# Adaptively modulated trunk block: gated convolution module, MLP, and final normalisation

A Trainium2 kernel in raw Bass, and a series of changes to it. Each change is traced through the code, then its result is given.

The kernel holds 512 tokens as 16 chunks of 128 features and runs modulated normalisation, a gated depthwise convolution module, an MLP built from paired block products, and a closing normalisation. SyncE streams weight units into `raw`; ScalarE copies a high part into `whi`, and VectorE or GpSimd subtracts it to leave the low part in `wlo`. TensorE accumulates high-by-high, high-by-low and low-by-high products in the eight PSUM banks, and also sums squares over partitions. Nothing is scheduled automatically: each engine runs its own program, and counted semaphores such as `whi_done`, `hlo_done`, `unit_done`, `s_lo` and `x2_done` order every producer before its readers and every reader before the next overwrite.

## The kernel

This version passes the check below. Parts that the changes do not touch are left out, as marked.

~~~python
from contextlib import ExitStack
import numpy as np
import concourse.bass as bass
from concourse import mybir
F32 = mybir.dt.float32
F32R = mybir.dt.float32r
ALU = mybir.AluOpType
ACT = mybir.ActivationFunctionType
ET = mybir.EngineType
P = 128
D = 2048
T = 512
KC = D // P
FF = 4 * D
BLK = 8
NBLK = FF // P // BLK
TAPS = 31
BEGIN = (29, 28)
SIDE = (30, 27, 26, 25, 24, 23)
SIDE_LAST = 5
PE_TAPS = 11
EPS = 1e-6
TILES = 16
U = TILES * P
RAW = 4
WS = 2
# ... lines 27 to 29 left out
ROW = 2 * T
A0, A1, B0, B1, C0, C1 = 0, 8, 32, 40, 48, 56
LO_POOL = B0 + 2
M_G1, M_SC2, M_SH2, M_G2 = 2 * KC, 3 * KC, 4 * KC, 5 * KC
ADA = 6 * KC
ADA_LN = 1
ADA_B0, ADA_B1, ADA_C0 = (0, 0, 1, 1, 3, 3, 3, 3), (1, 2, 3, 3, 3, 3, 3, 2), (3, 2, 2, 2, 2, 2, 0, 0)
ADA_B = 2 * KC
ADA_C = ADA_B + ADA_LN + sum(ADA_B0) + sum(ADA_B1)
G2_LATE = ADA_C + sum(ADA_C0)
SH2_EARLY = ADA_C - M_SH2
QUARTERS = D // T
PAIRS = 7
GATES = (2, 2, 2, 2, 2, 3, 3)
SUB = 4
NSUB = FF // P // SUB
HALF = U // 2
RING = 4
PROD = 7
FORM = SUB // 2 * (T // 2)
SLOTS_U = 2 * 2
LAST_PAIR = 2 * NSUB - 3
LAST_SLOTS = 2 * PROD + (LAST_PAIR - 1) * (SLOTS_U + PROD)
LATE = 14
HALVES = 24
SIDE_AT = {0: 1, 2: 2, 3: 3, 5: 4, 6: 5, 8: 6, 9: 7, 11: 8, 12: 9, 14: 10, 15: 11, 17: 12, 19: 13, 21: 14}
SQUARE_AT = {1: 0, 4: 1, 5: 2, 7: 3, 8: 4, 10: 5, 11: 6, 13: 7, 14: 8, 16: 9, 17: 10, 19: 11, 20: 12, 22: 13}
GLU_AT = {1: (4, 6), 2: (5, 14), 3: (6, 22), 5: (7, 3), 6: (8, 10), 7: (9, 16), 8: (10, 22), 10: (11, 8),
          11: (12, 15), 12: (13, 20)}
FIN_POOL = 11
SMALL_G1 = 2 * KC + 5 + 2
PARAMS = [("ada_b", ADA), ("norm1_g", KC), ("norm2_g", KC), ("final_g", KC), ("b_in", 2 * KC), ("b_dw", KC),
          ("ln_g", KC), ("ln_b", KC), ("b_out", KC), ("w_dw", KC * TAPS)]
COL, _n = {}, 0
for _name, _w in PARAMS:
    COL[_name] = _n
    _n += _w
NPAR = _n
def trunk_kernel(nc, xT, c, w, ada, par, out):
    x_d = xT.rearrange("(k p) t -> p k t", p=P)
    out_d = out.rearrange("(k p) t -> p k t", p=P)
    with ExitStack() as ctx:
        def sb(name, shape, dt=F32, scope=ctx):
            wide = int(np.prod(shape[1:])) % T == 0
            return scope.enter_context(nc.sbuf_tensor(name, shape, dt, align_bytes=ROW if wide else 32))
        def sem(name):
            return ctx.enter_context(nc.semaphore(name))
# ... lines 77 to 118 left out
        ps = ctx.enter_context(nc.psum_tensor("ps", [P, 8, T], F32))
        mu = ssum
        diags = adar[:, 1, 0:PE_TAPS * P]
        side_sum = (pacc[:], tb)
        products = (ta, ssum, rstd[:], adar[:, 0, 0:T], adar[:, 0, T:2 * T])
        scaled0, h32 = (ta, ssum), (tb, sq)
        x_squares = (sig, pacc, tb, sq)
        scaled, normed, silus = (ta, s1), (tb, s2), (sq, pacc, sig)
        normed2 = (ta, s1, tb, s2)
        late_squares = (pacc, sig)
        x1_squares = (sq, sig)
        hid = quad
        sums = (rstd[:], pr[:, COL["b_in"]:COL["b_in"] + FORM], csq[:])
        def f(ap):
            return ap.bitcast(F32)
        def ch(buf, k, lo=0, n=T):
            return buf[:, bass.ds(k * T + lo, n)]
        def col(name, k, n=1):
            return pr[:, bass.ds(COL[name] + k, n)]
# ... lines 138 to 206 left out
        x2_done = sem("x2_done")
        x2sq_done = sem("x2sq_done")
        ss2_done = sem("ss2_done")
        fg_done = sem("fg_done")
        fin_dve = sem("fin_dve")
        fin_pool = sem("fin_pool")
        block = ctx.enter_context(nc.Block())
        def loop(eng, n0, n1):
            return nc.Fori(n0, n1, engines=(eng,))
        def ada_share(n, j):
            return (j + 1) * n // 8 - j * n // 8
        def by_two(q):
            return q < A1 or B0 + 2 <= q
        def raw_slot(q):
            return raw[:, q % 2 if by_two(q) else q % RAW, :]
        def wait_raw(eng, q, off=0):
            if q < A1:
                eng.wait_ge(w0_in[q % 2], 16 * (q // 2 + 1))
            elif by_two(q):
                eng.wait_ge(w1_in[q % 2], 16 * ((q - B0 - 2) // 2 + 1))
            else:
                eng.wait_ge(raw_in[q % RAW], 16 * ((q - A1) // RAW + 1) + (16 // RAW) * off)
        def slot0(a):
            n = a % 8 if a < ADA0_DEEP else a % 4
            return (adar, raw, ada_h, ada_l)[n // 2][:, n if n < 4 else n % 2, :]
        def home(a):
            return a % 4 if a < ADA_B else (a + 2) % 4
        def ada_slot(a):
            if a < ADA_B:
                return slot0(a)
            return adar[:, home(a), :] if home(a) < 2 else raw[:, home(a), :]
        def wait_ada(eng, a):
# ... lines 239 to 243 left out
        def gate_at(g, i):
            x = g - 2
            return KC * (x // PAIRS) + sum(GATES[:x % PAIRS]) + i
        def gates_in(g):
            return GATES[(g - 2) % PAIRS]
        def shifts_until(k):
            return next(j + 1 for j in range(8) if k < SH2_EARLY + sum(ADA_C0[:j + 1]))
        def adds_until(c):
            return (len(SIDE) - 1) * c
        SIDE_ADDS = adds_until(KC - 1) + SIDE_LAST - 1
        def half_at(g):
            return PROD * g if g < 2 else 2 * PROD + (SLOTS_U + PROD) * (g - 2)
        def unit_at(g, v, h):
            return half_at(g) + 2 * v + h
        def prod_at(g, i):
            return half_at(g) + (SLOTS_U if g >= 2 else 0) + i
        def ring(buf, n):
            return buf[:, n % RING // 2, n % 2 * HALF:(n % 2 + 1) * HALF]
        def set_slot(g):
            return 2 if g in (0, LAST_PAIR + 1) else 0
        def quarter(g, n):
            s = set_slot(g)
            pair = raw[:, s:s + 2, :].rearrange("p a (b c n) -> p (a b) c n", b=2, c=4)
            return pair[:, :, n, :]
        def quarter_tiles(g, n):
            return quarter(g, n).rearrange("p u (j n) -> p u j n", j=2)
        def product_ring(buf, n):
            return ring(buf, n).rearrange("p (j u n) -> p u j n", j=2, u=4)
        def form(buf, i, j=None, tt=None):
            if j is None:
                return buf[:, i * FORM:(i + 1) * FORM].rearrange("p (j t) -> p j t", j=2)
            return buf[:, bass.ds(i * FORM + j * (T // 2) + tt * P, P)]
        def corner_of(r, c):
            return hid[:, 2 * c * T:2 * (c + 1) * T].rearrange("p (j t) -> p j t", j=2)[:, :, r * T // 2:(r + 1) * T // 2]
        def total(p, n, lo=0, size=2 * T):
            return xb[:, bass.ds(p * KC * T // 2 + n * 2 * T + lo, size)]
        def sum_of(s, n):
            return sums[(0, 1, 0 if s else 2, 1 if s else 0)[n]].rearrange("p (j t) -> p j t", j=2)
        def parked(v):
            return xb[:, KC * T // 2 + v * T:KC * T // 2 + (v + 1) * T]
        OPERAND = (0, 3, 0, 3, 1, 2, 1)
        TERMS = (None, None, 1, 3, None, 2, 4)
        FORM_ORDER = ((0, 1, 2, 3, 4, 5, 6), (0, 2, 3, 1, 4, 5, 6))
        @block.sync
        def _(sp):
            def load_unit(q, off=0):
                sp.wait_ge(wlo_done, q - RAW + 1 + off)
                sp.dma_start(raw[:, q % RAW:q % RAW + 1, :], w[:, bass.ds(q + off, 1), :]
                             ).then_inc(raw_in[q % RAW], 16)
            def load_unit0(q):
                if q >= 2:
                    sp.wait_ge(wlo_done, q - 1)
                sp.dma_start(raw[:, q % 2:q % 2 + 1, :], w[:, q:q + 1, :]).then_inc(w0_in[q % 2], 16)
            def load_ada0(a):
                if a >= 8:
                    sp.wait_ge(ada_used, a - 7 if a < ADA0_DEEP + 4 else a - ADA0_SLOTS + 1)
                n = a % 8 if a < ADA0_DEEP else a % 4
                sp.dma_start(slot0(a), ada[:, a, :]).then_inc(ada0_in[n], 16)
            def load_x(i):
                sp.dma_start(xb[:, 4 * i * T:4 * (i + 1) * T].rearrange("p (k t) -> p k t", t=T),
                             x_d[:, 4 * i:4 * i + 4, :]).then_inc(x_in[i], 16)
# ... lines 305 to 314 left out
            load_unit0(0)
            load_ada0(4)
            load_unit0(1)
            for a in range(5, 8):
                load_ada0(a)
            for q in range(2, A1):
                load_unit0(q)
                for a in range(4 * q, 4 * q + 4):
                    load_ada0(a)
            sp.dma_start(pr[:, COL["w_dw"]:NPAR], par[:, COL["w_dw"]:NPAR]).then_inc(taps_in, 16)
            for q in (A1, A1 + 1):
                sp.wait_ge(wlo_done, q - 1)
                sp.dma_start(raw[:, q % RAW:q % RAW + 1, :], w[:, q:q + 1, :]).then_inc(raw_in[q % RAW], 16)
            sp.wait_ge(ada_used, ADA0)
            with loop(ET.SP, 0, 5) as i:
                for q in range(RAW):
                    load_unit(A1 + 2 + q, 4 * i)
            for q, unit in ((B0 - 2, B0 - 1), (B0 - 1, B0 - 2), (B0, B0), (B0 + 1, B0 + 1)):
                sp.wait_ge(wlo_done, q - RAW + 1)
                sp.dma_start(raw[:, q % RAW:q % RAW + 1, :], w[:, unit:unit + 1, :]).then_inc(raw_in[q % RAW], 16)
            def x_again(g):
                sp.wait_ge(hf_ready, KC + 4 * g + 4)
                sp.dma_start(xb[:, 4 * g * T:4 * (g + 1) * T].rearrange("p (k t) -> p k t", t=T),
                             x_d[:, 4 * g:4 * g + 4, :]).then_inc(xr_in[g], 16)
            def load_unit_b(q):
                sp.wait_ge(wlo_done, q - 1)
                sp.dma_start(raw[:, q % 2:q % 2 + 1, :], w[:, q:q + 1, :]).then_inc(w1_in[q % 2], 16)
            def load_ada_b(a):
                if a < ADA_B + 2:
                    sp.wait_ge(wlo_done, B0 - 1 + a - ADA_B)
                elif a == ADA_B + 2:
                    sp.wait_ge(side_add, SIDE_ADDS)
# ... lines 347 to 379 left out
            def load_set(g):
                s, p = g // 2, g % 2
                first = C0 + 2 * BLK * (s // 2) + BLK + 4 * p
                for u in range(4):
                    row = raw[:, set_slot(g) + u // 2, u % 2 * HALF:(u % 2 + 1) * HALF]
                    sp.dma_start(row.rearrange("p (c n) -> p c n", c=2),
                                 w[:, first + u, :].rearrange("p (c n) -> p c n", c=2)[:, :, s % 2 * SUB * P:(s % 2 + 1) * SUB * P]
                                 ).then_inc(pset_in[g % 2], 16)
# ... lines 388 to 412 left out
            def load_gate(n):
                if n % KC == 0:
                    if n:
                        sp.wait_ge(gate_used, n)
                    else:
                        sp.wait_ge(form_lo, 2)
                    q = n // KC
                    sp.dma_start(csq[:], c[q * T:(q + 1) * T].partition_broadcast(P)).then_inc(csq_in, 16)
                if n:
                    sp.wait_ge(gate_used, n)
                else:
                    sp.wait_ge(ada_used, G2_LATE)
                sp.dma_start(adaq[:], ada[:, M_G2 + n % KC, n // KC * T:(n // KC + 1) * T]).then_inc(adaq_in, 16)
            load_units(2)
            sp.wait_ge(s_lo, prod_at(1, PROD - 1) + 1)
# ... lines 428 to 441 left out
                        sp.dma_start(xf[:, 4 * i * T:4 * (i + 1) * T].rearrange("p (k t) -> p k t", t=T),
                                     out_d[:, 4 * i:4 * i + 4, :]).then_inc(x1_back, 16)
                sp.wait_ge(s_lo, prod_at(g, PROD - 1) + 1)
                load_set(g + 1 if g < LAST_PAIR else g + 2)
                if g < LAST_PAIR:
                    load_gate(gate_at(g + 1, 0))
            stores = [(fin_dve, 0, 1), (fin_dve, 1, 1), (fin_dve, 2, 1), (fin_dve, 3, 1), (fin_pool, FIN_POOL, 1),
                      (fin_dve, 4, 1), (fin_pool, FIN_POOL + 1, 1), (fin_dve, 5, 2), (fin_pool, FIN_POOL + 2, 1),
                      (fin_dve, 7, 2), (fin_pool, FIN_POOL + 3, 1), (fin_dve, 9, FIN_POOL - 9),
                      (fin_pool, FIN_POOL + 4, KC - FIN_POOL - 4)]
            for done, n, m in stores:
                sp.wait_ge(done, n + m - (FIN_POOL if done is fin_pool else 0))
                sp.dma_start(out_d[:, n:n + m, :], xf[:, n * T:(n + m) * T].rearrange("p (k t) -> p k t", t=T)
                             ).then_inc(out_done, 16)
            sp.wait_ge(out_done, 16 * len(stores))
        @block.tensor
        def _(pe):
            def high(bank, slot, tile, x, first):
                return pe.matmul(ps[:, bank, :], whi[:, slot, tile * P:(tile + 1) * P], x, start=first, stop=False,
                                 skip_group_check=True)
            def low(bank, slot, tile, x, last):
                return pe.matmul(ps[:, bank, :], wlo[:, slot, tile * P:(tile + 1) * P], x, start=False, stop=last,
                                 skip_group_check=True)
            def outer_unit(q, s, h0, i=None):
                i, first = (0, s == 0) if i is None else (i, False)
                pe.wait_ge(whi_done, 2 * i + (q + s + 1))
                for kk in range(2):
                    k = 4 * i + (2 * s + kk)
                    pe.wait_ge(hhi_done, k + (h0 + 1))
                    for o in range(8):
                        high(o, s, 8 * kk + o, ch(hhi, k), first and kk == 0)
                    pe.wait_ge(hlo_done, k + (h0 + 1))
                    for o in range(8):
                        high(o, s, 8 * kk + o, ch(hlo, k), False)
                    if kk == 0:
                        pe.wait_ge(wlo_done, 2 * i + (q + s + 1))
                    for o in range(8):
                        last = low(o, s, 8 * kk + o, ch(hhi, k), False)
                last.then_inc(unit_done, 1)
            def outer_units(q, h0, order=range(8)):
                for s in range(2):
# ... lines 483 to 486 left out
                outer_unit(q, 0, h0, 3)
                pe.wait_ge(wlo_done, q + 8)
                pe.wait_ge(hlo_done, h0 + KC)
                for n, o in enumerate(order):
                    for kk in range(2):
                        k = KC - 2 + kk
                        high(o, 1, 8 * kk + o, ch(hhi, k), False)
                        high(o, 1, 8 * kk + o, ch(hlo, k), False)
                        last = low(o, 1, 8 * kk + o, ch(hhi, k), kk == 1)
                    last.then_inc(bank_done if n < 7 else unit_done, 1)
            def outer_units_first(q):
                for s in range(2):
                    outer_unit(q, s, 0)
                with loop(ET.PE, 1, 3) as i:
                    for s in range(2):
                        outer_unit(q, s, 0, i)
                outer_unit(q, 0, 0, 3)
                pe.wait_ge(whi_done, q + 8)
                pe.wait_ge(hhi_done, KC - 1)
                for o in range(8):
                    high(o, 1, o, ch(hhi, KC - 2), False)
                pe.wait_ge(hlo_done, KC - 1)
                for o in range(8):
                    high(o, 1, o, ch(hlo, KC - 2), False)
                pe.wait_ge(wlo_half, 1)
                pe.wait_ge(ada_used, ADA0)
                for o in range(8):
                    low(o, 1, o, ch(hhi, KC - 2), False)
                pe.wait_ge(hhi_done, KC)
                for o in range(3):
                    high(o, 1, 8 + o, ch(hhi, KC - 1), False)
                pe.wait_ge(hlo_done, KC)
                pe.wait_ge(wlo_done, q + 8)
                for o in range(8):
                    if o >= 3:
                        high(o, 1, 8 + o, ch(hhi, KC - 1), False)
                    high(o, 1, 8 + o, ch(hlo, KC - 1), False)
                    last = low(o, 1, 8 + o, ch(hhi, KC - 1), True)
                    last.then_inc(bank_done if o < 7 else unit_done, 1)
            def inner_unit(slot, bank, q, off=0):
                pe.wait_ge(whi_done, off + (q + 1))
                for k in range(KC):
                    high(bank, slot, k, ch(hhi, k), k == 0)
                    high(bank, slot, k, ch(hlo, k), False)
                pe.wait_ge(wlo_done, off + (q + 1))
                for k in range(KC):
                    last = low(bank, slot, k, ch(hhi, k), k == KC - 1)
                last.then_inc(unit_done, 1)
            def token_sums(bank, col0, src, start):
                for j in range(T // P):
                    last = pe.matmul(ps[:, bank, col0 + j:col0 + j + 1], src[:, j * P:(j + 1) * P], ones[:],
                                     start=start and j == 0, stop=False, skip_group_check=True)
                return last
            def keep_busy(n, bank, seen=None):
                if seen is not None:
                    pe.wait_ge(whi_done, seen)
                for _ in range(n):
                    pe.matmul(ps[:, bank, :], whi[:, 0, 0:P], whi[:, 0, 0:T], start=True, stop=True,
                              skip_group_check=True)
            def full_sum(bank, src, start):
                return pe.matmul(ps[:, bank, :], ones[:].to_broadcast([P, P]), src, start=start, stop=False,
                                 skip_group_check=True)
            def spread(bank, col0):
                for j in range(T // P):
                    last = pe.matmul(ps[:, bank, j * P:(j + 1) * P], st[:, col0 + j:col0 + j + 1].to_broadcast([P, P]),
                                     ident[:], start=j == 0, stop=False, skip_group_check=True)
                last.then_inc(spread_done, 1)
# ... lines 554 to 703 left out
                    for r in range(2):
                        for tt in range(2):
                            tile = total(m // 4, (3 - c if r else c), tt * T + m % 4 * P, P)
                            last = pe.matmul(ps[:, bank, (2 * r + tt) * P:(2 * r + tt + 1) * P], tile, ident[:],
                                             start=False, stop=False, skip_group_check=True)
                    last.then_inc(n_done, 1)
            pe.wait_ge(ss2_done, KC - 1)
            token_sums(0, 0, ssum, True)
            keep_busy(3, 3)
            pe.wait_ge(x2sq_done, KC)
            token_sums(0, 0, ta, False).then_inc(stat_done, 1)
            keep_busy(3, 3)
            pe.wait_ge(root_done, 4)
            spread(1, 8)
            spread(2, 8)
        @block.scalar
        def _(act):
            def split_hi(q, off=0):
                wait_raw(act, q, off)
                if q >= WS:
                    act.wait_ge(unit_done, q - WS + 1 + off)
                act.activation(whi[:, q % WS, :], raw_slot(q), ACT.Copy).then_inc(whi_done, 1)
            def preload(func):
                act.wait_ge(ones_set, 1)
                act.activation(dump[:], ones[:], func).then_inc(warm, 1)
            def root(n, bank):
                act.wait_ge(stat_done, n)
                if n == 1:
                    act.wait_ge(eps_set, 1)
                act.activation(st[:, 4:8], ps[:, bank, 0:4], ACT.Sqrt, scale=1.0 / D, bias=eps[:]).then_inc(var_done, 1)
            def copy_rstd(n, bank):
                act.wait_ge(spread_done, n)
                act.activation(rstd[:], ps[:, bank, :], ACT.Copy).then_inc(rstd_done, 1)
            def h_hi(k, n, src):
                act.wait_ge(hf_ready, n + 1)
                act.activation(ch(hhi, k), src[:], ACT.Copy).then_inc(hhi_done, 1)
            def c_silu(n):
                act.wait_ge(c_spread, n + 1)
                act.activation(csb[:, n * T:(n + 1) * T], ps[:, n, :], ACT.Silu).then_inc(cs_ready, 1)
# ... lines 743 to 755 left out
            act.wait_ge(xsq_used, KC // 2)
            act.activation(ta[0:1, :], ps[0:1, 6, :], ACT.Copy).then_inc(row_copied, 1)
            root(1, 5)
            split_hi(0)
            def scale_shift(k):
                act.wait_ge(ada_used, 2 * k + 1)
                act.activation(modb[:, 2 * k:2 * k + 1], mod[:, 2 * k:2 * k + 1], ACT.Identity,
                               scale=col("norm1_g", k), bias=b1p[:, k:k + 1]).then_inc(small, 1)
                act.wait_ge(ada_used, 2 * k + 2)
                act.activation(modb[:, 2 * k + 1:2 * k + 2], mod[:, 2 * k + 1:2 * k + 2], ACT.Identity,
                               bias=col("ada_b", 2 * k + 1)).then_inc(small, 1)
            def h_first(k):
                act.wait_ge(small, 2 * k + 5)
                act.wait_ge(scaled_done, k + 1)
                if k >= 2:
                    act.wait_ge(hlo_done, k - 1)
                act.activation(h32[k % 2][:], scaled0[k % 2][:], ACT.Identity, scale=modb[:, 2 * k:2 * k + 1],
                               bias=modb[:, 2 * k + 1:2 * k + 2]).then_inc(hf_ready, 1)
                h_hi(k, k, h32[k % 2])
            act.wait_ge(par_in, 16)
            act.wait_ge(small, 3)
            for k in range(KC):
                scale_shift(k)
                h_first(k)
                if k == 0:
                    copy_rstd(1, 7)
                if k == KC - 1:
                    preload(ACT.Sigmoid)
                if k % 2:
                    split_hi((k + 1) // 2)
            def sigmoid(c, bank, n):
                act.wait_ge(glu_done, n)
                act.activation(sig[:], ps[:, bank, :], ACT.Sigmoid, bias=col("b_in", c + KC)).then_inc(sig_done, 1)
            def c_square(c):
                act.wait_ge(conv_done, c + 1)
# ... lines 791 to 794 left out
            def tap(out, c, j, **kw):
                back = TAPS - 1 - j
                return act.activation(out[:, back:T], ch(xb, c, 0, T - back), scale=col("w_dw", c * TAPS + j), **kw)
            def begin_sums(c):
# ... lines 799 to 803 left out
                for n, j in enumerate(BEGIN):
                    tap(ps[:, 4 + 2 * n + c % 2, :], c, j, func=ACT.Copy).then_inc(acc_set, 1)
            def side_products(c):
                act.wait_ge(glu_done, c + 1)
                if c >= 2:
                    act.wait_ge(conv_done, c - 1)
                if c:
                    act.wait_ge(side_add, adds_until(c))
                tap(side_sum[c % 2], c, SIDE[0], func=ACT.Identity, bias=col("b_dw", c)).then_inc(side_mul, 1)
                for out, j in zip(products, SIDE[1:SIDE_LAST if c == KC - 1 else None]):
                    tap(out, c, j, func=ACT.Copy).then_inc(side_mul, 1)
            def diagonals(j0, j1):
                for j in range(j0, j1):
# ... lines 817 to 830 left out
            for i in range(HALVES):
                q, c = A1 + i, 4 + i // 2
                if i % 2 and c < KC - 1:
                    act.wait_ge(unit_done, q + 1)
                    sigmoid(c, 2 * (c % 2) + 1, c)
                if i < HALVES - 1:
# ... lines 837 to 852 left out
            split_hi(B0 + 1)
            preload(ACT.Sqrt)
            c_square(KC - 1)
            act.wait_ge(ln_var, 1)
            act.activation(st[:, 8:12], st[:, 4:8], ACT.Sqrt).then_inc(root_done, 1)
            act.wait_ge(spread_done, 2)
            act.activation(mu[:], ps[:, 4, :], ACT.Copy, scale=1.0 / D).then_inc(rstd_done, 1)
            preload(ACT.Silu)
            def z_hi(k):
                act.wait_ge(ac, k + 1)
                act.activation(ch(hhi, k), silus[k % 3][:], ACT.Copy).then_inc(hhi_done, 1)
            def z(k):
                if k == 1:
                    z_hi(0)
                if k < KC:
                    act.wait_ge(hf_ready, KC + k + 1)
                    if k >= 3:
                        act.wait_ge(hlo_done, KC + k - 2)
# ... lines 871 to 881 left out
            def bias_x(n):
                act.wait_ge(xr_in[n // 4], 16)
                act.activation(ch(xb, n), ch(xb, n), ACT.Identity, bias=g1b[:, n:n + 1]).then_inc(x1_biased, 1)
            def x1_square(n):
                act.wait_ge(x1_done, n + 1)
                if n >= 2:
                    act.wait_ge(ss1_done, n - 1)
                act.activation(x1_squares[n % 2][:], ch(xb, n), ACT.Square).then_inc(x1sq_done, 1)
            act.wait_ge(small, SMALL_G1 - 2)
# ... lines 891 to 1003 left out
            for g in range(2, LAST_PAIR + 1):
# ... lines 1005 to 1008 left out
                if (g - 2) % PAIRS == 0:
                    act.wait_ge(csq_in, 16 * ((g - 2) // PAIRS + 1))
                    act.activation(csq[:], csq[:], ACT.Silu).then_inc(csq_ready, 1)
                for v in range(2):
                    slot_hi(n + 2 * v + RING)
# ... lines 1014 to 1021 left out
                if g == LAST_PAIR:
                    for k in range(SUB):
                        act.wait_ge(hid_done, SUB * (NSUB - 2) + k + 1)
                        act.activation(ch(fhi, k), ch(hid, k), ACT.Copy).then_inc(late_hi, 1)
                for i in range(PROD):
                    slot_hi(prod_at(g, i) + RING)
            for m in range(BLK):
# ... lines 1029 to 1031 left out
                for n in (2 * m, 2 * m + 1):
                    act.wait_ge(x2_done, n + 1)
                    if n >= 2:
                        act.wait_ge(ss2_done, n - 1)
                    act.activation((ta if n % 2 else sq)[:], ch(xf, n), ACT.Square).then_inc(x2sq_done, 1)
                    act.wait_ge(x2sq_done, n + 1)
                    act.activation(ch(xf, n), ch(xf, n), ACT.Copy, scale=col("final_g", n)).then_inc(fg_done, 1)
            root(3, 0)
            copy_rstd(6, 2)
        @block.vector
        def _(dve):
            steps, n_shift = [0], [0]
            def chain(ins):
                steps[0] += 1
                ins.then_inc(dv, 1)
                dve.wait_ge(dv, steps[0])
            dve.memset(ones[:], 1.0).then_inc(ones_set, 1)
            dve.memset(eps[:], EPS).then_inc(eps_set, 1)
            def inverse(n):
                dve.wait_ge(var_done, n)
                dve.reciprocal(st[:, 8:12], st[:, 4:8]).then_inc(root_done, 1)
            def ada_reduce(a):
                wait_ada(dve, a)
                s = ada_slot(a)
                dve.scalar_tensor_tensor(s, s, 1.0, csb[:], ALU.mult, ALU.mult,
                                         accum_out=mod[:, a:a + 1]).then_inc(ada_used, 1)
            def lo_part(k, n, src):
                dve.wait_ge(hhi_done, n + 1)
                dve.tensor_tensor(ch(hlo, k), src[:], f(ch(hhi, k)), ALU.subtract).then_inc(hlo_done, 1)
            def scale_x(k):
                if k >= 2:
                    dve.wait_ge(hf_ready, k - 1)
                if k == 0:
                    dve.wait_ge(spread_done, 1)
                if k == 1:
                    dve.wait_ge(rstd_done, 1)
                dve.tensor_tensor(scaled0[k % 2][:], ch(xb, k), rstd[:] if k else ps[:, 7, :], ALU.mult
                                  ).then_inc(scaled_done, 1)
            def split_lo(q, off=0):
                dve.wait_ge(whi_done, q + 1 + off)
                dve.tensor_tensor(wlo[:, q % WS, :], raw_slot(q), f(whi[:, q % WS, :]), ALU.subtract
                                  ).then_inc(wlo_done, 1)
            def add_squares(n, done, seen, src=sq):
                dve.wait_ge(seen, n + 1)
                if n == 0:
                    dve.tensor_copy(ssum[:], src[:]).then_inc(done, 1)
                else:
                    dve.wait_ge(done, n)
                    dve.tensor_tensor(ssum[:], ssum[:], src[:], ALU.add).then_inc(done, 1)
            for i in range(KC // 2):
                one, two = x_squares[2 * i % 4], x_squares[2 * i % 4 + 1]
# ... lines 1083 to 1093 left out
            dve.tensor_scalar(b1p[:, 0:KC], pr[:, COL["ada_b"]:COL["ada_b"] + 2 * KC:2], 1.0, None, ALU.add
                              ).then_inc(small, 1)
            dve.tensor_scalar(b1p[:, KC:2 * KC], col("ada_b", M_SC2, KC), 1.0, None, ALU.add).then_inc(small, 1)
            dve.wait_ge(small, 2)
            dve.tensor_tensor(b1p[:, 0:KC], b1p[:, 0:KC], col("norm1_g", 0, KC), ALU.mult).then_inc(small, 1)
            scale_x(0)
            split_lo(0)
            for k in range(KC - 2):
                a = (4, ADA0, 6)[k] if k < 3 else 2 * k + 2
                if a < ADA0:
                    ada_reduce(a)
                scale_x(k + 1)
                lo_part(k, k, h32[k % 2])
                if a < ADA0:
                    ada_reduce(a + 1)
                if k % 2 and k < KC - 3:
                    split_lo((k + 1) // 2)
            q = A1 - 1
            scale_x(KC - 1)
            dve.wait_ge(whi_done, q + 1)
            dve.tensor_tensor(wlo[:, q % WS, 0:U // 2], raw_slot(q)[:, 0:U // 2], f(whi[:, q % WS, 0:U // 2]), ALU.subtract
                              ).then_inc(wlo_half, 1)
# ... lines 1116 to 1118 left out
            dve.tensor_tensor(wlo[:, q % WS, U // 2:U], raw_slot(q)[:, U // 2:U], f(whi[:, q % WS, U // 2:U]), ALU.subtract
                              ).then_inc(wlo_done, 1)
            lo_part(KC - 1, KC - 1, h32[(KC - 1) % 2])
            dve.wait_ge(hlo_done, KC)
# ... lines 1123 to 1227 left out
            def x1(n):
                if n < 7:
                    dve.wait_ge(bank_done, 7 + n + 1)
                else:
                    dve.wait_ge(unit_done, B1 + n - 7)
                dve.wait_ge(x1_biased, n + 1)
                dve.scalar_tensor_tensor(ch(xb, n), ps[:, n if n < 8 else n % 2, :], modb[:, M_G1 + n:M_G1 + n + 1],
                                         ch(xb, n), ALU.mult, ALU.add).then_inc(x1_done, 1)
# ... lines 1236 to 1240 left out
            for j in range(8):
# ... lines 1242 to 1259 left out
                    dve.wait_ge(ada_used, a)
                    dve.tensor_tensor(modb[:, M_SH2:a], mod[:, M_SH2:a], col("ada_b", M_SH2, SH2_EARLY), ALU.add
                                      ).then_inc(small, 1)
                if j < 7:
                    x1(8 + j)
                    split_lo(B1 + j + 2)
                    add_squares(7 + j, ss1_done, x1sq_done, x1_squares[(7 + j) % 2])
            x1(KC - 1)
            dve.wait_ge(small, SMALL_G1 + 3)
            inverse(2)
            def h2(k):
                if k >= 4:
                    dve.wait_ge(hlo_done, 2 * KC + k - 3)
                dve.scalar_tensor_tensor(normed2[k % 4][:], ch(xb, k), modb[:, M_SC2 + k:M_SC2 + k + 1],
                                         rstd[:] if k else ps[:, 3, :], ALU.mult, ALU.mult).then_inc(hf_ready, 1)
            def h2_lo(k):
                dve.wait_ge(hhi_done, 2 * KC + k + 1)
# ... lines 1277 to 1279 left out
            for k in range(4):
                h2(k)
                if k == 0:
                    dve.tensor_copy(rstd[:], ps[:, 3, :]).then_inc(rstd_done, 1)
                    dve.wait_ge(rstd_done, 4)
                else:
                    h2_lo(k - 1)
# ... lines 1287 to 1308 left out
            assert a == G2_LATE
            def term(g, n):
                out, of, by = ((0, 2, 0), (2, 3, 2), (3, 3, 0), (1, 3, 1))[n - 1]
                if n == 1:
                    dve.wait_ge(s_lo, prod_at(g, 0) + 1)
                else:
                    dve.wait_ge(t_done, 4 * g + n - 1)
                if n > 2:
                    dve.wait_ge(s_lo, prod_at(g, 1 if n == 3 else 4) + 1)
                dve.tensor_tensor(quarter(g, out), quarter(g, of), quarter(g, by), ALU.subtract).then_inc(t_done, 1)
            def slot_lo(n):
                if n >= LAST_SLOTS + BLK:
                    return
                dve.wait_ge(s_hi, n + 1)
                if n >= LAST_SLOTS:
                    m = n - LAST_SLOTS
                    src = raw[:, set_slot(LAST_PAIR + 1 + m // 4) + m % 4 // 2, m % 2 * HALF:(m % 2 + 1) * HALF]
                    dve.tensor_tensor(ring(wlo, n), src, f(ring(whi, n)), ALU.subtract).then_inc(s_lo, 1)
                    return
                g = n // PROD if n < 2 * PROD else 2 + (n - 2 * PROD) // (SLOTS_U + PROD)
                i = n - prod_at(g, 0)
                if i >= 0:
                    dve.tensor_tensor(product_ring(wlo, n), quarter_tiles(g, OPERAND[i]), f(product_ring(whi, n)),
                                      ALU.subtract).then_inc(s_lo, 1)
                    if g == 0 and i == 4:
                        term(0, 4)
                else:
                    src = raw[:, 2 + (i + SLOTS_U) // 2, i % 2 * HALF:(i % 2 + 1) * HALF]
                    dve.tensor_tensor(ring(wlo, n), src, f(ring(whi, n)), ALU.subtract).then_inc(s_lo, 1)
            def first_square(v):
                dve.wait_ge(first_relu, v + 1)
                dve.tensor_tensor(ch(hid, v), ch(hid, v), ch(hid, v), ALU.mult).then_inc(first_hidden, 1)
# ... lines 1341 to 1357 left out
                    ins = dve.tensor_tensor(out, corner_of(0, 1), sum_of(s, 1), ALU.subtract)
                else:
                    dve.wait_ge(form_lo, PROD * s + (4 if s else 3))
                    ins = dve.tensor_tensor(out, corner_of(1, 0), corner_of(0, 0), ALU.subtract)
                ins.then_inc(form_sum, 1)
            def form_rest(s, i):
                dve.wait_ge(form_hi, PROD * s + FORM_ORDER[s > 0].index(i) + 1)
                if i in (0, 4, 6):
                    src = corner_of(*((0, 0), (0, 1), (1, 1))[i // 2 - (i > 0)])
                else:
                    src = sum_of(s, {1: 2, 2: 0, 3: 1, 5: 3}[i])
                dve.tensor_tensor(form(dlo, i), src, f(form(dhi, i)), ALU.subtract).then_inc(form_lo, 1)
            def forms(s):
                for n in range(2 if s else 3):
# ... lines 1372 to 1448 left out
            for n in (2, 3):
                make_corner(1, n)
            def x2(n):
                dve.wait_ge(n_done, n + 1)
                dve.scalar_tensor_tensor(ch(xf, n), ps[:, (6 + n) % 8, :], modb[:, M_G2 + n:M_G2 + n + 1], ch(xf, n),
                                         ALU.mult, ALU.add).then_inc(x2_done, 1)
            g2 = modb[:, M_G2:M_G2 + KC]
            dve.wait_ge(gate_used, QUARTERS * KC)
            dve.tensor_tensor(g2, modq[:, 0:KC], col("ada_b", M_G2, KC), ALU.add).then_inc(gate_done, 1)
            for q in range(1, QUARTERS):
                dve.wait_ge(gate_done, q)
                dve.tensor_tensor(g2, g2, modq[:, q * KC:(q + 1) * KC], ALU.add).then_inc(gate_done, 1)
            dve.wait_ge(gate_done, QUARTERS)
            dve.wait_ge(x1_back, 16 * 4)
            for m in range(BLK - 1):
                x2(2 * m)
                x2(2 * m + 1)
                slot_lo(LAST_SLOTS + m + RING)
                add_squares(2 * m, ss2_done, x2sq_done, sq)
                add_squares(2 * m + 1, ss2_done, x2sq_done, ta)
            x2(KC - 2)
            add_squares(KC - 2, ss2_done, x2sq_done, sq)
            x2(KC - 1)
            inverse(3)
            dve.wait_ge(fg_done, KC)
            dve.wait_ge(spread_done, 5)
            for n in range(FIN_POOL):
                dve.tensor_tensor(ch(xf, n), ch(xf, n), ps[:, 1, :], ALU.mult).then_inc(fin_dve, 1)
        @block.gpsimd
        def _(pool):
            def split_lo(q, off=0):
                pool.wait_ge(whi_done, q + 1 + off)
                pool.tensor_tensor(wlo[:, q % WS, :], raw[:, q % RAW, :], f(whi[:, q % WS, :]), ALU.subtract
                                   ).then_inc(wlo_done, 1)
            def c_sums(c):
                pool.wait_ge(conv_done, c + 1)
                pool.wait_ge(s1_done, c + 1)
                pool.tensor_tensor(s1[:], s1[:], ch(xb, c), ALU.add).then_inc(s1_done, 1)
                pool.wait_ge(csq_done, c + 1)
                pool.wait_ge(s2_done, c + 1)
                square = sq if c < LATE else late_squares[c - LATE][:]
                pool.tensor_tensor(s2[:], s2[:], square, ALU.add).then_inc(s2_done, 1)
            pool.memset(ident[:], 0.0).then_inc(ident_clear, 1)
            pool.wait_ge(ident_clear, 1)
            pool.affine_select(out=ident[:], in_=ident[:], compare_op=ALU.not_equal, fill=1.0, base=0,
                               pattern=[[-1, P]], channel_multiplier=1).then_inc(ident_set, 1)
            pool.memset(s1[:], 0.0).then_inc(s1_done, 1)
            pool.memset(s2[:], 0.0).then_inc(s2_done, 1)
            pool.wait_ge(wlo_done, A1 + 1)
            split_lo(A1 + 1)
            def side_sums(c):
                part, n0 = side_sum[c % 2], adds_until(c)
                for n, j in enumerate(SIDE[1:SIDE_LAST if c == KC - 1 else None]):
                    cols = slice(TAPS - 1 - j, T)
                    pool.wait_ge(side_mul, len(SIDE) * c + n + 2)
                    if n:
                        pool.wait_ge(side_add, n0 + n)
                    pool.tensor_tensor(part[:, cols], part[:, cols], products[n][:, cols], ALU.add
                                       ).then_inc(side_add, 1)
            side_sums(0)
            for i in range(HALVES - 1):
                split_lo(A1 + i + 2)
                if i in SIDE_AT:
                    side_sums(SIDE_AT[i])
                if i in SQUARE_AT:
                    c_sums(SQUARE_AT[i])
            c_sums(LATE)
            side_sums(KC - 1)
            split_lo(B0 + 1)
            def term(g, n):
                out, of, by = ((0, 2, 0), (2, 3, 2), (3, 3, 0), (1, 3, 1))[n - 1]
                if n == 1:
                    pool.wait_ge(s_lo, prod_at(g, 0) + 1)
                pool.wait_ge(t_done, 4 * g + n - 1)
                if n > 2:
                    pool.wait_ge(s_lo, prod_at(g, 1 if n == 3 else 4) + 1)
                pool.tensor_tensor(quarter(g, out), quarter(g, of), quarter(g, by), ALU.subtract).then_inc(t_done, 1)
            for g in range(1, LAST_PAIR + 1):
                for n in range(1, 5):
                    term(g, n)
            pool.wait_ge(fg_done, KC)
            pool.wait_ge(rstd_done, 5)
            for n in range(FIN_POOL, KC):
                pool.tensor_tensor(ch(xf, n), ch(xf, n), rstd[:], ALU.mult).then_inc(fin_pool, 1)
def _tiles(m, rows, cols):
    t = m.reshape(m.shape[0] // P, P, m.shape[1] // P, P)[rows][:, :, cols]
    return t.transpose(1, 0, 2, 3).reshape(P, -1)
# ... lines 1536 to 1556 left out
def kernel(x, c, ada_w, ada_b, norm1_g, norm2_g, mlp_w1, mlp_w2, final_g, conv_w_in, conv_b_in, conv_w_dw,
# ... lines 1558 to 1560 left out
    def chunks(v):
        return np.asarray(v).reshape(-1, P).T
# ... lines 1563 to 1579 left out
    aps = {n: nc.dram_tensor(n, a.shape, F32, kind="ExternalInput").ap() for n, a in arrays.items()}
    out = nc.dram_tensor("out", (D, T), F32, kind="ExternalOutput").ap()
# ... lines 1582 to 1586 left out
~~~

## The check

Each version is built for the chip and then run in the instruction-level simulator with its race detector on. The run must end, and the outputs must be finite and agree with the reference within bounds. A version can fail by a data race (a PSUM bank conflict among them), a semaphore race, a deadlock, NaN or inf, wrong values, a read of memory that it has not written, or a refusal by the build. The simulator fills memory that was never written with NaN and refuses most reads of bytes that still belong to an earlier tile.

## Change 1, to the kernel above

~~~diff
--- before.py
+++ after.py
@@ -712,7 +712,7 @@
             keep_busy(3, 3)
             pe.wait_ge(x2sq_done, KC)
             token_sums(0, 0, ta, False).then_inc(stat_done, 1)
-            keep_busy(3, 3)
+            keep_busy(4, 3)
             pe.wait_ge(root_done, 4)
             spread(1, 8)
             spread(2, 8)
@@ -856,7 +856,7 @@
             act.wait_ge(ln_var, 1)
             act.activation(st[:, 8:12], st[:, 4:8], ACT.Sqrt).then_inc(root_done, 1)
             act.wait_ge(spread_done, 2)
-            act.activation(mu[:], ps[:, 4, :], ACT.Copy, scale=1.0 / D).then_inc(rstd_done, 1)
+            act.activation(mu[:], ps[:, 4, :], ACT.Copy).then_inc(rstd_done, 1)
             preload(ACT.Silu)
             def z_hi(k):
                 act.wait_ge(ac, k + 1)
~~~

The change issues one more filler matmul in the last `keep_busy` call, and drops `scale=1.0 / D` from the ScalarE copy of `ps[:, 4, :]` into `mu`. Two things are to be checked: whether bank 3 and the `whi` columns read are free for a fourth `keep_busy` matmul, and whether `ps[:, 4, :]` already holds the per-token mean that the readers of `mu` expect.

`keep_busy` issues its matmuls into `ps[:, bank, :]` from `whi[:, 0, 0:P]` and `whi[:, 0, 0:T]`, each with `start=True`. `x2(n)` reads bank `(6 + n) % 8`, so bank 3 is last read at `n` = 13. TensorE is already past `pe.wait_ge(ss2_done, KC - 1)`; the fifteenth add waits for `x2sq_done` 15, which follows `x2_done` 15. Behind the third `stat_done`, ScalarE has only `root(3, 0)` and `copy_rstd(6, 2)`, which write `st` and `rstd`. Bank 3 and `whi` are free, and the fourth filler is harmless.

GpSimd's `c_sums` adds `ch(xb, c)` into `s1` undivided, and `full_sum` multiplies its source by `ones[:]`, set to 1.0. Neither helper divides by the width. In the passing kernel `scale=1.0 / D` on the copy into `mu` supplies that division, with `D = 2048`. The diff alters no writer of `ps[:, 4, :]` and no reader of `mu`. Every element of `mu` is therefore 2048 times what its readers are written for, and the convolution module is normalised about a wrong mean. The output values are wrong.

Verdict: it gives wrong values.

Result: the version gave wrong values.

~~~text
output 0 (1, 512, 2048): relative error 1.060e+00 (under 2e-2 is asked for); farthest at (0, 60, 1203): 1.1765246391296387 for -9.686102867126465
~~~

## Change 2, to the kernel above

~~~diff
--- before.py
+++ after.py
@@ -56,7 +56,9 @@
 SQUARE_AT = {1: 0, 4: 1, 5: 2, 7: 3, 8: 4, 10: 5, 11: 6, 13: 7, 14: 8, 16: 9, 17: 10, 19: 11, 20: 12, 22: 13}
 GLU_AT = {1: (4, 6), 2: (5, 14), 3: (6, 22), 5: (7, 3), 6: (8, 10), 7: (9, 16), 8: (10, 22), 10: (11, 8),
           11: (12, 15), 12: (13, 20)}
-FIN_POOL = 11
+FIN_ACT = 3
+FIN_POOL = 12
+FIN_BANKS = (6, 7, 4)
 SMALL_G1 = 2 * KC + 5 + 2
 PARAMS = [("ada_b", ADA), ("norm1_g", KC), ("norm2_g", KC), ("final_g", KC), ("b_in", 2 * KC), ("b_dw", KC),
           ("ln_g", KC), ("ln_b", KC), ("b_out", KC), ("w_dw", KC * TAPS)]
@@ -128,6 +130,7 @@
         late_squares = (pacc, sig)
         x1_squares = (sq, sig)
         hid = quad
+        turned = (csq, adaq, tb)
         sums = (rstd[:], pr[:, COL["b_in"]:COL["b_in"] + FORM], csq[:])
         def f(ap):
             return ap.bitcast(F32)
@@ -210,6 +213,7 @@
         fg_done = sem("fg_done")
         fin_dve = sem("fin_dve")
         fin_pool = sem("fin_pool")
+        fin_turned, fin_scaled, fin_back, fin_act = sem("fin_turned"), sem("fin_scaled"), sem("fin_back"), sem("fin_act")
         block = ctx.enter_context(nc.Block())
         def loop(eng, n0, n1):
             return nc.Fori(n0, n1, engines=(eng,))
@@ -445,12 +449,12 @@
                 load_set(g + 1 if g < LAST_PAIR else g + 2)
                 if g < LAST_PAIR:
                     load_gate(gate_at(g + 1, 0))
-            stores = [(fin_dve, 0, 1), (fin_dve, 1, 1), (fin_dve, 2, 1), (fin_dve, 3, 1), (fin_pool, FIN_POOL, 1),
-                      (fin_dve, 4, 1), (fin_pool, FIN_POOL + 1, 1), (fin_dve, 5, 2), (fin_pool, FIN_POOL + 2, 1),
-                      (fin_dve, 7, 2), (fin_pool, FIN_POOL + 3, 1), (fin_dve, 9, FIN_POOL - 9),
-                      (fin_pool, FIN_POOL + 4, KC - FIN_POOL - 4)]
+            stores = [(fin_dve, 3, 2), (fin_dve, 5, 1), (fin_act, 0, 1), (fin_dve, 6, 2), (fin_pool, FIN_POOL, 1),
+                      (fin_dve, 8, 2), (fin_pool, FIN_POOL + 1, 2), (fin_dve, 10, 2), (fin_act, 1, 2),
+                      (fin_pool, FIN_POOL + 3, 1)]
+            first_of = {fin_dve: FIN_ACT, fin_pool: FIN_POOL, fin_act: 0}
             for done, n, m in stores:
-                sp.wait_ge(done, n + m - (FIN_POOL if done is fin_pool else 0))
+                sp.wait_ge(done, n + m - first_of[done])
                 sp.dma_start(out_d[:, n:n + m, :], xf[:, n * T:(n + m) * T].rearrange("p (k t) -> p k t", t=T)
                              ).then_inc(out_done, 16)
             sp.wait_ge(out_done, 16 * len(stores))
@@ -707,15 +711,30 @@
                             last = pe.matmul(ps[:, bank, (2 * r + tt) * P:(2 * r + tt + 1) * P], tile, ident[:],
                                              start=False, stop=False, skip_group_check=True)
                     last.then_inc(n_done, 1)
+            def turn(n, src):
+                for j in range(T // P):
+                    last = pe.matmul(ps[:, FIN_BANKS[n], j * P:(j + 1) * P], src[:, j * P:(j + 1) * P], ident[:],
+                                     start=j == 0, stop=False, skip_group_check=True)
+                return last
+            def turn_tokens(n):
+                pe.wait_ge(fg_done, n + 1)
+                turn(n, ch(xf, n)).then_inc(fin_turned, 1)
+            def turn_back(n):
+                pe.wait_ge(fin_scaled, (T // P) * (n + 1))
+                turn(n, turned[n]).then_inc(fin_back, 1)
             pe.wait_ge(ss2_done, KC - 1)
             token_sums(0, 0, ssum, True)
-            keep_busy(3, 3)
+            turn_tokens(0)
             pe.wait_ge(x2sq_done, KC)
             token_sums(0, 0, ta, False).then_inc(stat_done, 1)
-            keep_busy(3, 3)
+            turn_tokens(1)
             pe.wait_ge(root_done, 4)
             spread(1, 8)
             spread(2, 8)
+            turn_back(0)
+            turn_tokens(2)
+            turn_back(1)
+            turn_back(2)
         @block.scalar
         def _(act):
             def split_hi(q, off=0):
@@ -1037,7 +1056,22 @@
                     act.wait_ge(x2sq_done, n + 1)
                     act.activation(ch(xf, n), ch(xf, n), ACT.Copy, scale=col("final_g", n)).then_inc(fg_done, 1)
             root(3, 0)
+            def scale_tokens(n):
+                act.wait_ge(fin_turned, n + 1)
+                act.wait_ge(root_done, 4)
+                for j in range(T // P):
+                    act.activation(turned[n][:, j * P:(j + 1) * P], ps[:, FIN_BANKS[n], j * P:(j + 1) * P], ACT.Copy,
+                                   scale=st[:, 8 + j:9 + j]).then_inc(fin_scaled, 1)
+            def copy_back(n):
+                act.wait_ge(fin_back, n + 1)
+                act.activation(ch(xf, n), ps[:, FIN_BANKS[n], :], ACT.Copy).then_inc(fin_act, 1)
+            scale_tokens(0)
+            scale_tokens(1)
             copy_rstd(6, 2)
+            copy_back(0)
+            scale_tokens(2)
+            copy_back(1)
+            copy_back(2)
         @block.vector
         def _(dve):
             steps, n_shift = [0], [0]
@@ -1361,7 +1395,7 @@
                     ins = dve.tensor_tensor(out, corner_of(1, 0), corner_of(0, 0), ALU.subtract)
                 ins.then_inc(form_sum, 1)
             def form_rest(s, i):
-                dve.wait_ge(form_hi, PROD * s + FORM_ORDER[s > 0].index(i) + 1)
+                dve.wait_ge(form_hi, PROD * s + ((0, 2, 3, 1, 4, 5, 6) if s else range(PROD)).index(i) + 1)
                 if i in (0, 4, 6):
                     src = corner_of(*((0, 0), (0, 1), (1, 1))[i // 2 - (i > 0)])
                 else:
@@ -1460,19 +1494,17 @@
                 dve.tensor_tensor(g2, g2, modq[:, q * KC:(q + 1) * KC], ALU.add).then_inc(gate_done, 1)
             dve.wait_ge(gate_done, QUARTERS)
             dve.wait_ge(x1_back, 16 * 4)
-            for m in range(BLK - 1):
+            for m in range(BLK):
                 x2(2 * m)
                 x2(2 * m + 1)
                 slot_lo(LAST_SLOTS + m + RING)
                 add_squares(2 * m, ss2_done, x2sq_done, sq)
-                add_squares(2 * m + 1, ss2_done, x2sq_done, ta)
-            x2(KC - 2)
-            add_squares(KC - 2, ss2_done, x2sq_done, sq)
-            x2(KC - 1)
+                if m < BLK - 1:
+                    add_squares(2 * m + 1, ss2_done, x2sq_done, ta)
             inverse(3)
             dve.wait_ge(fg_done, KC)
             dve.wait_ge(spread_done, 5)
-            for n in range(FIN_POOL):
+            for n in range(FIN_ACT, FIN_POOL):
                 dve.tensor_tensor(ch(xf, n), ch(xf, n), ps[:, 1, :], ALU.mult).then_inc(fin_dve, 1)
         @block.gpsimd
         def _(pool):
~~~

The change hands output chunks 0 to 2 to ScalarE through transposes on TensorE, redraws the store list, and runs `x2(KC - 1)` before `add_squares(KC - 2, ...)`. Two things are to be checked: whether every earlier access to banks 6, 7, 4 and to `csq`, `adaq`, `tb` has ended before `turn` and `scale_tokens` write them, and whether the reordered VectorE tail leaves every wait satisfiable.

`x2(n)` reads bank `(6 + n) % 8`: bank 6 last at `n` = 8, bank 7 at 9, bank 4 at 14. `turn_tokens(0)` stands behind `pe.wait_ge(ss2_done, KC - 1)`. That count comes from `add_squares(14)`, which waits for `x2sq_done` 15, raised only after `x2_done` 15, so all three banks have been read. The Trainium skill, "PSUM — Partial Sum Buffer", states that VectorE's queue is strict FIFO, so its earlier uses of `csq`, `adaq` and `tb`, the 64 gates included, end before that add too. GpSimd's `tb` adds precede its `split_lo(B0 + 1)`. ScalarE writes the three buffers only after `fin_turned`. `turn_back(n)` waits for `4 * (n + 1)` of `fin_scaled`, four per chunk.

`x2(15)` waits for `n_done` 16, raised in the TensorE loop above the `ss2_done` wait. `add_squares(14)` needs square 14, which asks for `ss2_done` 13; square 15 asks for 14, posted one pass earlier. The last `slot_lo` receives `LAST_SLOTS + 11` and returns. The store waits reach 9, 4 and 3, exactly what `fin_dve`, `fin_pool` and `fin_act` receive. TensorE posts `fin_turned` 2 before its `root_done` wait, ScalarE posts `fin_scaled` 8 before its first `fin_back` wait, and `fin_scaled` 12 needs only `fin_back` 1 and `fin_turned` 3, both posted ahead of `turn_back(2)`. So every wait is met.

Verdict: it passes the check.

Result: the version passed the check.

## Change 3, on top of change 2

~~~diff
--- before.py
+++ after.py
@@ -1395,7 +1395,7 @@
                     ins = dve.tensor_tensor(out, corner_of(1, 0), corner_of(0, 0), ALU.subtract)
                 ins.then_inc(form_sum, 1)
             def form_rest(s, i):
-                dve.wait_ge(form_hi, PROD * s + ((0, 2, 3, 1, 4, 5, 6) if s else range(PROD)).index(i) + 1)
+                dve.wait_ge(form_hi, PROD * s + FORM_ORDER[s > 0].index(i) + 1)
                 if i in (0, 4, 6):
                     src = corner_of(*((0, 0), (0, 1), (1, 1))[i // 2 - (i > 0)])
                 else:
@@ -1494,13 +1494,15 @@
                 dve.tensor_tensor(g2, g2, modq[:, q * KC:(q + 1) * KC], ALU.add).then_inc(gate_done, 1)
             dve.wait_ge(gate_done, QUARTERS)
             dve.wait_ge(x1_back, 16 * 4)
-            for m in range(BLK):
+            for m in range(BLK - 1):
                 x2(2 * m)
                 x2(2 * m + 1)
                 slot_lo(LAST_SLOTS + m + RING)
                 add_squares(2 * m, ss2_done, x2sq_done, sq)
-                if m < BLK - 1:
-                    add_squares(2 * m + 1, ss2_done, x2sq_done, ta)
+                add_squares(2 * m + 1, ss2_done, x2sq_done, ta)
+            x2(KC - 2)
+            add_squares(KC - 2, ss2_done, x2sq_done, sq)
+            x2(KC - 1)
             inverse(3)
             dve.wait_ge(fg_done, KC)
             dve.wait_ge(spread_done, 5)
~~~

The change peels the last pass off VectorE's `x2` loop, putting `x2(KC - 1)` after `add_squares(KC - 2, ...)`, and indexes `FORM_ORDER` in `form_rest` again. Two things are to be checked: whether `ss2_done` at `KC - 1`, now reached before `x2(KC - 1)`, still guards all that TensorE does next, and whether the `slot_lo` call that disappears issued no instruction.

`ss2_done` reaches 15 with `add_squares(KC - 2, ss2_done, x2sq_done, sq)`, and `x2(15)` now follows it. `x2(15)` reads bank `(6 + 15) % 8` = 5 and rewrites `ch(xf, 15)`. Behind its `ss2_done` wait TensorE sums `ssum` into bank 0, then `turn_tokens(0)` reads `ch(xf, 0)` and writes bank 6. It then stops at `pe.wait_ge(x2sq_done, KC)`, and ScalarE makes the sixteenth square only after `x2_done` 16. What follows uses banks 0, 7, 1, 2, 6 and 4. None of it touches bank 5, and the fifteenth add is the last write to `ssum`. No circle forms: that add needs `x2sq_done` 15, whose square needs `x2_done` 15, not 16.

`slot_lo` returns at once when `n >= LAST_SLOTS + BLK`. With `RING = 4` and `BLK = 8`, the dropped pass `m` = 7 would have passed `LAST_SLOTS + 11`, so no instruction disappears. `FORM_ORDER` holds `(0, 1, 2, 3, 4, 5, 6)` and `(0, 2, 3, 1, 4, 5, 6)`, whose indices equal those of `range(PROD)` and the literal, so each `form_hi` wait keeps its count.

Verdict: it passes the check.

Result: the version passed the check.

## Change 4, to the kernel above

~~~diff
--- before.py
+++ after.py
@@ -57,6 +57,7 @@
 GLU_AT = {1: (4, 6), 2: (5, 14), 3: (6, 22), 5: (7, 3), 6: (8, 10), 7: (9, 16), 8: (10, 22), 10: (11, 8),
           11: (12, 15), 12: (13, 20)}
 FIN_POOL = 11
+PLAIN = (4, 6)
 SMALL_G1 = 2 * KC + 5 + 2
 PARAMS = [("ada_b", ADA), ("norm1_g", KC), ("norm2_g", KC), ("final_g", KC), ("b_in", 2 * KC), ("b_dw", KC),
           ("ln_g", KC), ("ln_b", KC), ("b_out", KC), ("w_dw", KC * TAPS)]
@@ -123,6 +124,7 @@
         products = (ta, ssum, rstd[:], adar[:, 0, 0:T], adar[:, 0, T:2 * T])
         scaled0, h32 = (ta, ssum), (tb, sq)
         x_squares = (sig, pacc, tb, sq)
+        plain_h = (sig, pacc)
         scaled, normed, silus = (ta, s1), (tb, s2), (sq, pacc, sig)
         normed2 = (ta, s1, tb, s2)
         late_squares = (pacc, sig)
@@ -229,6 +231,8 @@
         def slot0(a):
             n = a % 8 if a < ADA0_DEEP else a % 4
             return (adar, raw, ada_h, ada_l)[n // 2][:, n if n < 4 else n % 2, :]
+        def h_of(k):
+            return plain_h[k % 2] if k // 2 in PLAIN else h32[k % 2]
         def home(a):
             return a % 4 if a < ADA_B else (a + 2) % 4
         def ada_slot(a):
@@ -291,7 +295,9 @@
                 sp.dma_start(raw[:, q % RAW:q % RAW + 1, :], w[:, bass.ds(q + off, 1), :]
                              ).then_inc(raw_in[q % RAW], 16)
             def load_unit0(q):
-                if q >= 2:
+                if q - 2 in PLAIN:
+                    sp.wait_ge(unit_done, q - 1)
+                elif q >= 2:
                     sp.wait_ge(wlo_done, q - 1)
                 sp.dma_start(raw[:, q % 2:q % 2 + 1, :], w[:, q:q + 1, :]).then_inc(w0_in[q % 2], 16)
             def load_ada0(a):
@@ -318,12 +324,18 @@
             for a in range(5, 8):
                 load_ada0(a)
             for q in range(2, A1):
-                load_unit0(q)
+                if q - 2 not in PLAIN:
+                    load_unit0(q)
                 for a in range(4 * q, 4 * q + 4):
                     load_ada0(a)
+                if q - 2 in PLAIN:
+                    load_unit0(q)
             sp.dma_start(pr[:, COL["w_dw"]:NPAR], par[:, COL["w_dw"]:NPAR]).then_inc(taps_in, 16)
             for q in (A1, A1 + 1):
-                sp.wait_ge(wlo_done, q - 1)
+                if q - 2 in PLAIN:
+                    sp.wait_ge(unit_done, q - 1)
+                else:
+                    sp.wait_ge(wlo_done, q - 1)
                 sp.dma_start(raw[:, q % RAW:q % RAW + 1, :], w[:, q:q + 1, :]).then_inc(raw_in[q % RAW], 16)
             sp.wait_ge(ada_used, ADA0)
             with loop(ET.SP, 0, 5) as i:
@@ -494,13 +506,20 @@
                         high(o, 1, 8 * kk + o, ch(hlo, k), False)
                         last = low(o, 1, 8 * kk + o, ch(hhi, k), kk == 1)
                     last.then_inc(bank_done if n < 7 else unit_done, 1)
+            def plain_unit(u):
+                pe.wait_ge(w0_in[u % 2], 16 * (u // 2 + 1))
+                for kk in range(2):
+                    pe.wait_ge(hf_ready, 2 * u + kk + 1)
+                    for o in range(8):
+                        last = pe.matmul(ps[:, o, :], raw[:, u % 2, (8 * kk + o) * P:(8 * kk + o + 1) * P],
+                                         plain_h[kk][:], start=False, stop=False, skip_group_check=True)
+                last.then_inc(unit_done, 1)
             def outer_units_first(q):
-                for s in range(2):
-                    outer_unit(q, s, 0)
-                with loop(ET.PE, 1, 3) as i:
-                    for s in range(2):
-                        outer_unit(q, s, 0, i)
-                outer_unit(q, 0, 0, 3)
+                for n in range(7):
+                    if n in PLAIN:
+                        plain_unit(n)
+                    else:
+                        outer_unit(q, n % 2, 0, n // 2 if n > 1 else None)
                 pe.wait_ge(whi_done, q + 8)
                 pe.wait_ge(hhi_done, KC - 1)
                 for o in range(8):
@@ -769,9 +788,11 @@
                 act.wait_ge(scaled_done, k + 1)
                 if k >= 2:
                     act.wait_ge(hlo_done, k - 1)
-                act.activation(h32[k % 2][:], scaled0[k % 2][:], ACT.Identity, scale=modb[:, 2 * k:2 * k + 1],
+                if k // 2 in PLAIN[1:]:
+                    act.wait_ge(unit_done, PLAIN[0] + 1)
+                act.activation(h_of(k)[:], scaled0[k % 2][:], ACT.Identity, scale=modb[:, 2 * k:2 * k + 1],
                                bias=modb[:, 2 * k + 1:2 * k + 2]).then_inc(hf_ready, 1)
-                h_hi(k, k, h32[k % 2])
+                h_hi(k, k, h_of(k))
             act.wait_ge(par_in, 16)
             act.wait_ge(small, 3)
             for k in range(KC):
@@ -781,7 +802,9 @@
                     copy_rstd(1, 7)
                 if k == KC - 1:
                     preload(ACT.Sigmoid)
-                if k % 2:
+                if k % 2 and (k + 1) // 2 in PLAIN:
+                    act.sem_inc(whi_done, 1)
+                elif k % 2:
                     split_hi((k + 1) // 2)
             def sigmoid(c, bank, n):
                 act.wait_ge(glu_done, n)
@@ -1100,13 +1123,19 @@
             split_lo(0)
             for k in range(KC - 2):
                 a = (4, ADA0, 6)[k] if k < 3 else 2 * k + 2
+                lo_first = k >= 4 and k % 2 == 0 and k // 2 not in PLAIN
+                if lo_first:
+                    lo_part(k, k, h_of(k))
                 if a < ADA0:
                     ada_reduce(a)
                 scale_x(k + 1)
-                lo_part(k, k, h32[k % 2])
+                if not lo_first:
+                    lo_part(k, k, h_of(k))
                 if a < ADA0:
                     ada_reduce(a + 1)
-                if k % 2 and k < KC - 3:
+                if k % 2 and (k + 1) // 2 in PLAIN:
+                    dve.sem_inc(wlo_done, 1)
+                elif k % 2 and k < KC - 3:
                     split_lo((k + 1) // 2)
             q = A1 - 1
             scale_x(KC - 1)
~~~

The change multiplies units 4 and 6 of the first product straight from `raw` and `plain_h`, without the high and low split, and moves some `lo_part` calls earlier. Two things are to be checked: whether `raw`, `sig` and `pacc` are rewritten only after `plain_unit` and `lo_part` have read them, and whether `whi_done` and `wlo_done`, raised by `sem_inc`, keep their meaning for every waiter.

Units 4 and 6 both use `raw[:, 0]`. `load_unit0(6)` waits for `unit_done` 5 and the load of unit 8 for `unit_done` 7, the counts raised by the last matmuls of `plain_unit(4)` and `plain_unit(6)`. `sig` and `pacc` take chunks 8 and 9, then 12 and 13. Before chunk 12 ScalarE waits for `unit_done` 5 and `hlo_done` 11, so `plain_unit(4)` and `lo_part` of 8 and 9 have read them. Afterwards `pe.wait_ge(hlo_done, KC)` precedes the first `bank_done`, so `lo_part` of 12 and 13 ends before any bank is released.

The `sem_inc` calls follow passes `k` = 7 and 11, so both counts still read one more than the unit. On ScalarE, `h_hi(7)` has waited for `hf_ready` 8, posted by an activation behind `split_hi(3)`. On VectorE, `lo_part(7)` has waited for `hhi_done` 8, which needs `scaled_done` 8 from `scale_x(7)`, behind `split_lo(3)`. These queues are strict FIFO (the Trainium skill, "PSUM — Partial Sum Buffer"). At `k` = 11, `hf_ready` 12 and `scale_x(11)` cover unit 5 likewise. No count arrives ahead of an unfinished split.

Verdict: it passes the check.

Result: the version passed the check.

## Change 5, to the kernel above

~~~diff
--- before.py
+++ after.py
@@ -1263,7 +1263,7 @@
                 if j < 7:
                     x1(8 + j)
                     split_lo(B1 + j + 2)
-                    add_squares(7 + j, ss1_done, x1sq_done, x1_squares[(7 + j) % 2])
+                add_squares(7 + j, ss1_done, x1sq_done, x1_squares[(7 + j) % 2])
             x1(KC - 1)
             dve.wait_ge(small, SMALL_G1 + 3)
             inverse(2)
@@ -1330,8 +1330,13 @@
                 if i >= 0:
                     dve.tensor_tensor(product_ring(wlo, n), quarter_tiles(g, OPERAND[i]), f(product_ring(whi, n)),
                                       ALU.subtract).then_inc(s_lo, 1)
-                    if g == 0 and i == 4:
-                        term(0, 4)
+                    if g and i == 0:
+                        term(g, 1)
+                        term(g, 2)
+                    if g and i == 1:
+                        term(g, 3)
+                    if i == 4:
+                        term(g, 4)
                 else:
                     src = raw[:, 2 + (i + SLOTS_U) // 2, i % 2 * HALF:(i % 2 + 1) * HALF]
                     dve.tensor_tensor(ring(wlo, n), src, f(ring(whi, n)), ALU.subtract).then_inc(s_lo, 1)
~~~

The change runs `add_squares(7 + j, ...)` for `j == 7` too, and has VectorE's `slot_lo` issue `term(g, 1)` to `term(g, 4)` for later pairs. Two things are to be checked: whether the statistics count `x1_squares` of chunk 14 exactly once with `ss1_done` as its waiters expect, and whether each `quarter(g, out)` is subtracted exactly once, `t_done` rising by four per pair.

`add_squares` rewrites `ssum` after two waits: `seen`, raised by ScalarE, and `done`, raised by VectorE itself. At `j == 7` the new call has `n` = 14 and waits for `x1sq_done` 15 and `ss1_done` 14. The passing kernel already counts every chunk's square once, and the diff removes no count. Its VectorE adds all stand ahead of the new call, since only `x1(KC - 1)` and one wait separate that call from `inverse(2)`, which consumes the finished statistic. `root` takes its sums from PSUM, where `token_sums` puts them, so TensorE reads `ssum` once the earlier adds are complete. The new call waits for nothing from TensorE, so it can overwrite `ssum` during that read. This is the data race, and chunk 14 would also enter twice.

GpSimd's block runs `term(g, n)` for every `g` from 1 to `LAST_PAIR` and `n` from 1 to 4. VectorE now issues the same four, so each `quarter(g, out)` is subtracted twice and `t_done` rises by eight per pair. That second fault lies in the MLP pairs, after `inverse(2)` and `h2`, so the unordered write to `ssum` is met first.

Verdict: it fails with a data race.

Result: the version failed with a data race.

~~~text
RaceCondition: Single-core race (core 0)
WRITE(quad) without proper synchronization with prior op READ(quad) which is PE instruction #2376, but this WRITE is only synchronized with PE instructions through #2327.
Prior Instruction I-2295 :  PE Matmult wait:S[ss1_done]>=15 out=[dt.float32@ps_set+1024:[[4096, 128], [1, 1]]] in=[dt.float32@ones_set:[[1, 128], [1, 1]], dt.float32@quad_set+1536:[[2048, 128], [1, 128]]] start_tensor_calc=True stop_tensor_calc=False tile_size=(128, 128) tile_position=(0, 0) 
Current Instruction I-13392 : DVE TensorTensor wait:S[ss1_done]>=14 out=[dt.float32@quad_set+1536:[[2048, 128], [1, 512]]] in=[dt.float32@quad_set+1536:[[2048, 128], [1, 512]], dt.float32@quad_set+1024:[[2048, 128], [1, 512]]] op=AluOpType.add  update:S[ss1_done]++1
~~~

## Change 6, on top of change 4

~~~diff
--- before.py
+++ after.py
@@ -1292,7 +1292,7 @@
                 if j < 7:
                     x1(8 + j)
                     split_lo(B1 + j + 2)
-                    add_squares(7 + j, ss1_done, x1sq_done, x1_squares[(7 + j) % 2])
+                add_squares(7 + j, ss1_done, x1sq_done, x1_squares[(7 + j) % 2])
             x1(KC - 1)
             dve.wait_ge(small, SMALL_G1 + 3)
             inverse(2)
@@ -1359,8 +1359,13 @@
                 if i >= 0:
                     dve.tensor_tensor(product_ring(wlo, n), quarter_tiles(g, OPERAND[i]), f(product_ring(whi, n)),
                                       ALU.subtract).then_inc(s_lo, 1)
-                    if g == 0 and i == 4:
-                        term(0, 4)
+                    if g and i == 0:
+                        term(g, 1)
+                        term(g, 2)
+                    if g and i == 1:
+                        term(g, 3)
+                    if i == 4:
+                        term(g, 4)
                 else:
                     src = raw[:, 2 + (i + SLOTS_U) // 2, i % 2 * HALF:(i % 2 + 1) * HALF]
                     dve.tensor_tensor(ring(wlo, n), src, f(ring(whi, n)), ALU.subtract).then_inc(s_lo, 1)
@@ -1390,7 +1395,7 @@
                     ins = dve.tensor_tensor(out, corner_of(1, 0), corner_of(0, 0), ALU.subtract)
                 ins.then_inc(form_sum, 1)
             def form_rest(s, i):
-                dve.wait_ge(form_hi, PROD * s + FORM_ORDER[s > 0].index(i) + 1)
+                dve.wait_ge(form_hi, PROD * s + ((0, 2, 3, 1, 4, 5, 6) if s else range(PROD)).index(i) + 1)
                 if i in (0, 4, 6):
                     src = corner_of(*((0, 0), (0, 1), (1, 1))[i // 2 - (i > 0)])
                 else:
~~~

The change adds an `add_squares` call at `j == 7`, issues every later pair's `term` calls from VectorE's `slot_lo`, and spells out the order tuple in `form_rest`. Two things are to be checked: whether VectorE and GpSimd together perform each `term(g, n)` once, with `t_done` counting accordingly, and whether `ssum` and TensorE's remaining sums take in each of the `x1_squares` once.

GpSimd's block runs `for g in range(1, LAST_PAIR + 1):` with all four `term(g, n)` in each pass. VectorE's `slot_lo` now issues `term(g, 1)` and `term(g, 2)` at `i == 0`, `term(g, 3)` at `i == 1` and `term(g, 4)` at `i == 4` for the same pairs. Each is performed twice and `t_done` rises by eight per pair, which is a fault. It lies in the MLP pairs, which VectorE reaches only after `inverse(2)` and `h2`. The tuple in `form_rest` gives the same indices as `FORM_ORDER`.

The call at `j == 7` adds `x1_squares[0]` of chunk 14 into `ssum`, waiting for `x1sq_done` 15 and `ss1_done` 14. The version it starts from already takes in each square once, and all of its VectorE adds precede this call, because `inverse(2)` stands just behind it and needs the finished statistic. Their last increment lets TensorE's `token_sums` read `ssum`, which is how `root` gets its PSUM columns. ScalarE and VectorE raise both semaphores that the new add awaits; TensorE raises neither. The add therefore rewrites `ssum` unordered against TensorE's read, and this race is met first.

Verdict: it fails with a data race.

Result: the version failed with a data race.

~~~text
RaceCondition: Single-core race (core 0)
WRITE(quad) without proper synchronization with prior op READ(quad) which is PE instruction #2312, but this WRITE is only synchronized with PE instructions through #2263.
Prior Instruction I-2278 :  PE Matmult wait:S[ss1_done]>=15 out=[dt.float32@ps_set+1024:[[4096, 128], [1, 1]]] in=[dt.float32@ones_set:[[1, 128], [1, 1]], dt.float32@quad_set+1536:[[2048, 128], [1, 128]]] start_tensor_calc=True stop_tensor_calc=False tile_size=(128, 128) tile_position=(0, 0) 
Current Instruction I-13371 : DVE TensorTensor wait:S[ss1_done]>=14 out=[dt.float32@quad_set+1536:[[2048, 128], [1, 512]]] in=[dt.float32@quad_set+1536:[[2048, 128], [1, 512]], dt.float32@quad_set+1024:[[2048, 128], [1, 512]]] op=AluOpType.add  update:S[ss1_done]++1
~~~
